# Input layer norm split across the scalar, vector and GpSimd engines, with an earlier first weight split and finer tensor-engine waits at the kernel's start

A Trainium2 kernel in raw Bass, reviewed for correctness before it was run.

## The reference

~~~python
import math
import jax, jax.numpy as jnp
from jax import lax
import numpy as np
D_MODEL = 2048
BATCH = 1
SEQ = 256
DEPTH = 1
CHUNK = 64
N_META = 16
LEFT_PAD = CHUNK - N_META
Q_BLOCK = 128
MLA_HEADS = 16
Q_LORA = 512
KV_LORA = 512
QK_NOPE = 128
QK_ROPE = 64
V_HEAD = 128
MLA_WIDTH = MLA_HEADS * V_HEAD
MLA_SCALE = (QK_NOPE + QK_ROPE) ** -0.5
RET_HEADS = 8
RET_DK = 256
RET_DV = 256
RET_WIDTH = RET_HEADS * RET_DV
ROPE_BASE = 10000.0
IN_SIZES = (Q_LORA, KV_LORA, QK_ROPE, RET_HEADS * RET_DK, RET_HEADS * RET_DK, RET_WIDTH, RET_WIDTH, D_MODEL, D_MODEL)
IN_WIDTH = sum(IN_SIZES)
N_GROUPS = 4
EXPERTS_PER_GROUP = 8
N_EXPERTS = N_GROUPS * EXPERTS_PER_GROUP
TOP_K = 2
D_FF_EXPERT = 512
MOE_BLOCK = 128
ALPHA = (2.0 * DEPTH) ** 0.25
BETA = (8.0 * DEPTH) ** -0.25
LN_EPS = 1e-5
kernel_name = 'hybrid_mla_retention_hmoe_deepnorm'
def layer_norm(x, g, b):
    xf = x.astype(jnp.float32)
    mu = jnp.mean(xf, -1, keepdims=True)
    var = jnp.mean(jnp.square(xf - mu), -1, keepdims=True)
    y = (xf - mu) * lax.rsqrt(var + LN_EPS) * g.astype(jnp.float32) + b.astype(jnp.float32)
    return y.astype(x.dtype)
def rms_norm(x, g):
    xf = x.astype(jnp.float32)
    y = xf * lax.rsqrt(jnp.mean(jnp.square(xf), -1, keepdims=True) + LN_EPS) * g.astype(jnp.float32)
    return y.astype(x.dtype)
def rope_tables(pos, dim):
    inv = ROPE_BASE ** (-jnp.arange(0, dim, 2, dtype=jnp.float32) / dim)
    ang = pos.astype(jnp.float32)[:, None] * inv[None, :]
    return jnp.cos(ang), jnp.sin(ang)
def apply_rope(x, cos, sin):
    xf = x.astype(jnp.float32)
    x1, x2 = jnp.split(xf, 2, axis=-1)
    return jnp.concatenate([x1 * cos - x2 * sin, x2 * cos + x1 * sin], axis=-1).astype(x.dtype)
def split_columns(t, sizes):
    outs, start = [], 0
    for s in sizes:
        outs.append(t[..., start:start + s])
        start += s
    return outs
def mla_branch(c_q, c_kv, k_r, w_uq, w_ukv, cq_g, ckv_g, cos, sin, valid, cid):
    bn, lp, _ = c_q.shape
    q = (rms_norm(c_q, cq_g) @ w_uq).reshape(bn, lp, MLA_HEADS, QK_NOPE + QK_ROPE)
    q_nope = q[..., :QK_NOPE]
    q_rope = apply_rope(q[..., QK_NOPE:], cos[:, None, :], sin[:, None, :])
    kv = (rms_norm(c_kv, ckv_g) @ w_ukv).reshape(bn, lp, MLA_HEADS, QK_NOPE + V_HEAD)
    k_nope, v = kv[..., :QK_NOPE], kv[..., QK_NOPE:]
    k_rope = apply_rope(k_r, cos, sin)
    nb = lp // Q_BLOCK
    def to_blocks(t):
        return t.reshape(bn, nb, Q_BLOCK, *t.shape[2:]).swapaxes(0, 1)
    def attend(args):
        qn, qr, qcid = args
        s = (jnp.einsum('bqhd,bkhd->bhqk', qn, k_nope) + jnp.einsum('bqhd,bkd->bhqk', qr, k_rope)).astype(jnp.float32) * MLA_SCALE
        mask = valid[None, :] & (cid[None, :] <= qcid[:, None])
        s = jnp.where(mask[None, None], s, -1e30)
        p = jax.nn.softmax(s, axis=-1).astype(v.dtype)
        return jnp.einsum('bhqk,bkhd->bqhd', p, v)
    o = lax.map(attend, (to_blocks(q_nope), to_blocks(q_rope), cid.reshape(nb, Q_BLOCK)))
    return o.swapaxes(0, 1).reshape(bn, lp, MLA_WIDTH)
def retention_branch(q, k, v, g, gn_g, cos, sin):
    bn, lp, _ = q.shape
    q = apply_rope(q.reshape(bn, lp, RET_HEADS, RET_DK), cos[:, None, :], sin[:, None, :]).astype(jnp.float32)
    k = apply_rope(k.reshape(bn, lp, RET_HEADS, RET_DK), cos[:, None, :], sin[:, None, :]).astype(jnp.float32) * (RET_DK ** -0.5)
    v = v.reshape(bn, lp, RET_HEADS, RET_DV).astype(jnp.float32)
    log_gamma = jnp.log(1.0 - 2.0 ** (-5.0 - jnp.arange(RET_HEADS, dtype=jnp.float32)))
    j = jnp.arange(CHUNK, dtype=jnp.float32)
    diff = j[:, None] - j[None, :]
    intra = jnp.where(diff[None] >= 0, jnp.exp(jnp.maximum(diff, 0.0)[None] * log_gamma[:, None, None]), 0.0)
    xi = jnp.exp((j + 1.0)[:, None] * log_gamma[None, :])
    zeta = jnp.exp((CHUNK - 1.0 - j)[:, None] * log_gamma[None, :])
    gamma_chunk = jnp.exp(CHUNK * log_gamma)
    nc = lp // CHUNK
    def chunks(t):
        return t.reshape(bn, nc, CHUNK, RET_HEADS, t.shape[-1]).swapaxes(0, 1)
    def step(state, inp):
        qc, kc, vc = inp
        s = jnp.einsum('bnhd,bmhd->bhnm', qc, kc) * intra[None]
        o = jnp.einsum('bhnm,bmhe->bnhe', s, vc) + jnp.einsum('bnhd,bhde->bnhe', qc, state) * xi[None, :, :, None]
        state = state * gamma_chunk[None, :, None, None] + jnp.einsum('bmhd,bmhe->bhde', kc * zeta[None, :, :, None], vc)
        return state, o
    state0 = jnp.zeros((bn, RET_HEADS, RET_DK, RET_DV), jnp.float32)
    _, o = lax.scan(step, state0, (chunks(q), chunks(k), chunks(v)))
    o = o.swapaxes(0, 1).reshape(bn, lp, RET_HEADS, RET_DV)
    mu = jnp.mean(o, -1, keepdims=True)
    var = jnp.mean(jnp.square(o - mu), -1, keepdims=True)
    o = ((o - mu) * lax.rsqrt(var + LN_EPS)).reshape(bn, lp, RET_WIDTH) * gn_g.astype(jnp.float32)
    return (jax.nn.silu(g.astype(jnp.float32)) * o).astype(g.dtype)
def mixer_stage(h, w_in, w_uq, w_ukv, cq_g, ckv_g, ret_gn_g, w_pa, w_pb, w_out):
    bn, length, _ = h.shape
    lp = -(-(LEFT_PAD + length) // Q_BLOCK) * Q_BLOCK
    hp = jnp.pad(h, ((0, 0), (LEFT_PAD, lp - LEFT_PAD - length), (0, 0)))
    proj = hp @ w_in
    c_q, c_kv, k_r, rq, rk, rv, rg, ga, gb = split_columns(proj, IN_SIZES)
    idx = jnp.arange(lp)
    cid = idx // CHUNK
    valid = (idx >= LEFT_PAD) & (idx < LEFT_PAD + length)
    pos = idx - LEFT_PAD
    cos_a, sin_a = rope_tables(pos, QK_ROPE)
    cos_b, sin_b = rope_tables(pos, RET_DK)
    o_a = mla_branch(c_q, c_kv, k_r, w_uq, w_ukv, cq_g, ckv_g, cos_a, sin_a, valid, cid)
    o_b = retention_branch(rq, rk, rv, rg, ret_gn_g, cos_b, sin_b)
    sl = slice(LEFT_PAD, LEFT_PAD + length)
    merged = jax.nn.sigmoid(ga[:, sl]) * (o_a[:, sl] @ w_pa) + jax.nn.sigmoid(gb[:, sl]) * (o_b[:, sl] @ w_pb)
    return merged @ w_out
def grouped_expert_ffn(xf, e_id, w1, w3, w2):
    n_tok, d = xf.shape
    n_assign = e_id.shape[0]
    n_blocks = -(-n_assign // MOE_BLOCK) + N_EXPERTS
    cap = n_blocks * MOE_BLOCK
    order = jnp.argsort(e_id)
    e_sorted = e_id[order]
    counts = jnp.bincount(e_id, length=N_EXPERTS)
    starts = jnp.cumsum(counts) - counts
    padded = (counts + MOE_BLOCK - 1) // MOE_BLOCK * MOE_BLOCK
    p_end = jnp.cumsum(padded)
    p_start = p_end - padded
    slot_sorted = (p_start[e_sorted] + jnp.arange(n_assign) - starts[e_sorted]).astype(jnp.int32)
    slot = jnp.zeros((n_assign,), jnp.int32).at[order].set(slot_sorted)
    tok_of_slot = jnp.full((cap,), n_tok, jnp.int32).at[slot].set(jnp.arange(n_assign, dtype=jnp.int32) // TOP_K)
    x_slots = jnp.concatenate([xf, jnp.zeros((1, d), xf.dtype)], axis=0)[tok_of_slot].reshape(n_blocks, MOE_BLOCK, d)
    blk_e = jnp.minimum(jnp.searchsorted(p_end, jnp.arange(n_blocks) * MOE_BLOCK, side='right'), N_EXPERTS - 1)
    def ffn(args):
        xb, e = args
        return (jax.nn.silu(xb @ w1[e]) * (xb @ w3[e])) @ w2[e]
    y = lax.map(ffn, (x_slots, blk_e)).reshape(cap, d)
    return y[slot]
def hier_moe(h, w_group, b_group, w_expert, b_expert, w1, w3, w2):
    bn, length, d = h.shape
    n_tok = bn * length
    xf = h.reshape(n_tok, d)
    tok = jnp.arange(n_tok)
    g_logits = (xf @ w_group).astype(jnp.float32)
    g_sel = jnp.argmax(g_logits + b_group.astype(jnp.float32), axis=-1)
    g_prob = jax.nn.softmax(g_logits, axis=-1)[tok, g_sel]
    e_logits = (xf @ w_expert).astype(jnp.float32).reshape(n_tok, N_GROUPS, EXPERTS_PER_GROUP)[tok, g_sel]
    e_bias = b_expert.astype(jnp.float32).reshape(N_GROUPS, EXPERTS_PER_GROUP)[g_sel]
    _, e_local = lax.top_k(e_logits + e_bias, TOP_K)
    e_w = jax.nn.softmax(jnp.take_along_axis(e_logits, e_local, axis=-1), axis=-1) * g_prob[:, None]
    e_id = (g_sel[:, None] * EXPERTS_PER_GROUP + e_local).reshape(-1).astype(jnp.int32)
    y = grouped_expert_ffn(xf, e_id, w1, w3, w2)
    out = jnp.einsum('nkd,nk->nd', y.reshape(n_tok, TOP_K, d), e_w.astype(y.dtype))
    return out.reshape(bn, length, d)
def setup_inputs(seed: int = 0) -> dict:
    key = jax.random.key(seed)
    ks = jax.random.split(key, 24)
    f32 = jnp.float32
    def nrm(k, shape, scale):
        return jax.random.normal(k, shape, f32) * scale
    return {
        'x': nrm(ks[0], (BATCH, SEQ, D_MODEL), 1.0),
        'meta': nrm(ks[1], (N_META, D_MODEL), 1.0),
        'ln_in_g': 1.0 + nrm(ks[2], (D_MODEL,), 0.02),
        'ln_in_b': nrm(ks[3], (D_MODEL,), 0.02),
        'w_in': nrm(ks[4], (DEPTH, D_MODEL, IN_WIDTH), D_MODEL ** -0.5),
        'w_uq': nrm(ks[5], (DEPTH, Q_LORA, MLA_HEADS * (QK_NOPE + QK_ROPE)), Q_LORA ** -0.5),
        'w_ukv': nrm(ks[6], (DEPTH, KV_LORA, MLA_HEADS * (QK_NOPE + V_HEAD)), KV_LORA ** -0.5),
        'cq_g': 1.0 + nrm(ks[7], (DEPTH, Q_LORA), 0.02),
        'ckv_g': 1.0 + nrm(ks[8], (DEPTH, KV_LORA), 0.02),
        'ret_gn_g': 1.0 + nrm(ks[9], (DEPTH, RET_WIDTH), 0.02),
        'w_pa': nrm(ks[10], (DEPTH, MLA_WIDTH, D_MODEL), BETA * MLA_WIDTH ** -0.5),
        'w_pb': nrm(ks[11], (DEPTH, RET_WIDTH, D_MODEL), BETA * RET_WIDTH ** -0.5),
        'w_out': nrm(ks[12], (DEPTH, D_MODEL, D_MODEL), BETA * D_MODEL ** -0.5),
        'ln1_g': 1.0 + nrm(ks[13], (DEPTH, D_MODEL), 0.02),
        'ln1_b': nrm(ks[14], (DEPTH, D_MODEL), 0.02),
        'w_group': nrm(ks[15], (DEPTH, D_MODEL, N_GROUPS), D_MODEL ** -0.5),
        'b_group': nrm(ks[16], (DEPTH, N_GROUPS), 0.01),
        'w_expert': nrm(ks[17], (DEPTH, D_MODEL, N_EXPERTS), D_MODEL ** -0.5),
        'b_expert': nrm(ks[18], (DEPTH, N_EXPERTS), 0.01),
        'w1': nrm(ks[19], (DEPTH, N_EXPERTS, D_MODEL, D_FF_EXPERT), D_MODEL ** -0.5),
        'w3': nrm(ks[20], (DEPTH, N_EXPERTS, D_MODEL, D_FF_EXPERT), D_MODEL ** -0.5),
        'w2': nrm(ks[21], (DEPTH, N_EXPERTS, D_FF_EXPERT, D_MODEL), BETA * D_FF_EXPERT ** -0.5),
        'ln2_g': 1.0 + nrm(ks[22], (DEPTH, D_MODEL), 0.02),
        'ln2_b': nrm(ks[23], (DEPTH, D_MODEL), 0.02),
    }
def reference(x, meta, ln_in_g, ln_in_b, w_in, w_uq, w_ukv, cq_g, ckv_g, ret_gn_g, w_pa, w_pb, w_out, ln1_g, ln1_b, w_group, b_group, w_expert, b_expert, w1, w3, w2, ln2_g, ln2_b):
    bn = x.shape[0]
    h = jnp.concatenate([jnp.broadcast_to(meta[None].astype(x.dtype), (bn, N_META, D_MODEL)), x], axis=1)
    h = layer_norm(h, ln_in_g, ln_in_b)
    for l in range(DEPTH):
        mix = mixer_stage(h, w_in[l], w_uq[l], w_ukv[l], cq_g[l], ckv_g[l], ret_gn_g[l], w_pa[l], w_pb[l], w_out[l])
        h = layer_norm(ALPHA * h + mix, ln1_g[l], ln1_b[l])
        ffn = hier_moe(h, w_group[l], b_group[l], w_expert[l], b_expert[l], w1[l], w3[l], w2[l])
        h = layer_norm(ALPHA * h + ffn, ln2_g[l], ln2_b[l])
    return h[:, N_META:]
_drawn_inputs = setup_inputs
def setup_inputs(seed=0):
    import zlib
    import numpy as np
    out = dict(_drawn_inputs(seed))
    spreads = {}
    factors = {'w_uq': 2.671,
     'cq_g': 8.0,
     'ckv_g': 8.0,
     'ret_gn_g': 32.166,
     'b_expert': 16.603,
     'ln2_g': 22.495,
     'ln2_b': 22.981,
     'b_group': 40.806}
    for name, (base, spread) in spreads.items():
        noise = np.random.default_rng([zlib.crc32(name.encode()), seed]).standard_normal(out[name].shape)
        drawn = base * np.exp(spread * noise) if base else spread * noise
        out[name] = __import__('jax').numpy.asarray(drawn.astype(out[name].dtype))
    for name, factor in factors.items():
        out[name] = (out[name] * factor).astype(out[name].dtype)
    return out
~~~

## The kernel before

This version passed the check below.

Parts that the change does not touch are left out, as marked.

~~~python
from contextlib import ExitStack
import concourse.bass as bass
from concourse import mybir
F32 = mybir.dt.float32
F32R = mybir.dt.float32r
I32 = mybir.dt.int32
U32 = mybir.dt.uint32
ALU = mybir.AluOpType
ACT = mybir.ActivationFunctionType
AXX = mybir.AxisListType.X
P = 128
D_MODEL = 2048
KD = D_MODEL // P
N_META = 16
SEQ = 256
TT = SEQ // P
LT = N_META + SEQ
X0, X1 = N_META, N_META + P
EPS = 1e-5
ALPHA = 2.0 ** 0.25
H_MLA, NOPE, ROPE, VH = 16, 128, 64, 128
RANK = 512
KR = RANK // P
MLA_SCALE = (NOPE + ROPE) ** -0.5
MLA_PAIRS = H_MLA // 2
H_RET, DK = 8, 256
RET_PAIRS = H_RET // 2
C_CQ, C_CKV, C_KR = 0, 512, 1024
LAT_BANK, SS_BANK = (0, 4), (6, 5)
C_RQ = C_KR + ROPE
C_RK, C_RV, C_RG = C_RQ + 2048, C_RQ + 4096, C_RQ + 6144
C_GA, C_GB = C_RQ + 8192, C_RQ + 10240
N_GROUPS, PER_GROUP = 4, 8
N_EXP = N_GROUPS * PER_GROUP
FF = 512
KF = FF // P
SLOTS = 64
ROUNDS = SEQ // SLOTS
U = 2048
RING1 = 4
RING2 = 8
HELD = 4
N_CKV = 0
N_CQ = N_CKV + 4
N_KR = N_CQ + 4
N_KV = N_KR + 1
N_Q = N_KV + MLA_PAIRS
N_GA = N_Q + MLA_PAIRS
N_PA = N_GA + 16
N_RET = N_PA + 16
N_GB = N_RET + 16 * RET_PAIRS
N_OUT = N_GB + 32
N_UNITS = N_OUT + 16
# ... lines 54 to 68 left out
def moe_trunk(nc, ins, out):
# ... lines 70 to 78 left out
    def sem(name):
        return ctx.enter_context(nc.semaphore(name))
    with ctx:
# ... lines 82 to 131 left out
        K0 = 204800
        ident = place("ident", [P, P], K0)
        rot = place("rot", [P, P], K0 + 512)
        ones = place("ones", [P, P], K0 + 1024)
        cos_b = place("cos_b", [P, LT], K0 + 2560)
        sin_b = place("sin_b", [P, LT], K0 + 3648)
        kr = place("kr", [P, LT], K0 + 4736)
        rowmask = place("rowmask", [1, P], K0 + 5824)
        rowmask_r = place("rowmask_r", [1, P], K0 + 5824, F32R)
        ones_r = place("ones_r", [1, 64], 203904, F32R)
        lngb = place("lngb", [P, 2, KD], K0 + 6336)
        lng, lnb = lngb[:, 0, :], lngb[:, 1, :]
        cg = place("cg", [P, 2, KR], K0 + 6464)
        gng = place("gng", [P, KD], K0 + 6496)
        bst = place("bst", [P, 3, 4, 6], K0 + 6560)
        mv = place("mv", [P, 3, 2], K0 + 6848)
        var = place("var", [P, 4], K0 + 6880)
        rstd = place("rstd", [P, 4], K0 + 6912)
        half = place("half", [P, 4], K0 + 6944)
        gst = place("gst", [P, TT, 6], K0 + 6976)
        gmv = place("gmv", [P, 2, TT, 2], K0 + 7040)
        marks = place("marks", [P, 8], K0 + 7808)
        gap = place("gap", [P, 1], K0 + 7072 + 512)
        grow = place("grow", [2 * KD, P], K0 + 7072)
        nmu0 = place("nmu0", [P, TT], K0 + 7776)
        rs0 = place("rs0", [P, TT], K0 + 7840)
        xr = place("xr", [P, TT, D_MODEL], 98304)
        gr = place("gr", [P, 2, D_MODEL], 114688)
        ps = ctx.enter_context(nc.psum_tensor("ps", [P, 8, 512], F32))
        s_const = sem("s_const")
        s_x = [sem(f"s_x{t}") for t in range(TT + 1)]
        s_msk = sem("s_msk")
        s_raw = [sem(f"s_raw{i}") for i in range(RING1)]
        s_wh = sem("s_wh")
        s_wl = sem("s_wl")
        s_wused = sem("s_wused")
        s_half = sem("s_half")
        s_var = sem("s_var")
        s_rstd = sem("s_rstd")
        s_xn = sem("s_xn")
        s_tr = sem("s_tr")
        s_hv = sem("s_hv")
        s_hh = sem("s_hh")
        s_hl = sem("s_hl")
        s_lat = sem("s_lat")
        s_ss = sem("s_ss")
        s_sv = sem("s_sv")
        s_sq = sem("s_sq")
        s_cn = sem("s_cn")
        s_ch = sem("s_ch")
        s_cl = sem("s_cl")
        s_krc = sem("s_krc")
        s_krot = sem("s_krot")
        s_kr = sem("s_kr")
        s_gt0 = sem("s_gt0")
        s_gc0 = sem("s_gc0")
        s_gst = sem("s_gst")
        s_rd = sem("s_rd")
        s_rx = [sem(f"s_rx{j}") for j in range(4)]
        s_dve = sem("s_dve")
        s_qc = sem("s_qc")
        s_kc = sem("s_kc")
# ... lines 194 to 221 left out
        w_pa, w_pb, w_out = ins["w_pa"][0], ins["w_pb"][0], ins["w_out"][0]
        def rows(w, u, c0, width=512):
            return w[512 * u:512 * (u + 1), bass.ds(c0, width)].rearrange("(k p) n -> p k n", p=P)
        def unit_view(t, slot, width=512):
            return t[:, slot, 0:4 * width].rearrange("p (k n) -> p k n", k=4)
        CONSTS = [(ident[:, :], ins["ident"]), (lng[:, :], ins["ln_in_g"]),
# ... lines 228 to 232 left out
        N_CONST = len(CONSTS)
        XR = (10, 22)
        X_SPLIT = [sum(y not in XR for y in range(x)) for x in range(25)]
        PAIRS = N_EXP // 2
        SCRATCH_ROWS = 2 * SEQ
        OUTSIDE = 4 * SCRATCH_ROWS
# ... lines 239 to 293 left out
        gscr = nc.dram_tensor("gscr", (2, D_MODEL), F32).ap()
        yscr = nc.dram_tensor("yscr", (SCRATCH_ROWS, D_MODEL), F32).ap()
# ... lines 296 to 359 left out
        G_AT = (4, 6, 8, 10, 16, 18, 20, 22)
        FIRST_BANK = (7, 6, 5, 4, 3, 2, 7, 6)
        G_FIRST = (8, 9, 10, 11, 16, 18, 20, 22)
        def sync_experts(sp):
            def load(turn, x, src):
# ... lines 365 to 370 left out
                else:
                    if n == RING2:
                        sp.wait_ge(s_h1, TT)
                        sp.wait_ge(s_lg, 1)
                        sp.dma_start(ln2g[:, :], ins["ln2_g"].broadcast_to([P, D_MODEL])).then_inc(s_ln2, 16)
                    done(sp, turn, x - RING2)
                sp.dma_start(unit_view(raw2, slot2(x)) if len(src.shape) == 3 else raw2[:, slot2(x), :],
# ... lines 378 to 405 left out
            for t in range(TT):
                for r in range(2):
                    sp.dma_start(yrow[:, t, r, :], yscr[SEQ * r + P * t:SEQ * r + P * (t + 1), :]).then_inc(s_y[2 * t + r], 16)
            sp.dma_start(ln2b[:, :], ins["ln2_b"].broadcast_to([P, D_MODEL])).then_inc(s_ln2b, 16)
            rows_out = out[0].rearrange("(t p) d -> p t d", p=P)
            for i in range(2 * TT):
# ... lines 412 to 414 left out
            sp.wait_ge(s_res, 16 * 2 * TT)
        def stage_constants(pool):
            pool.wait_ge(s_m, 9)
            for dst, src in ((ln1g[:, :], ins["ln1_g"].broadcast_to([P, D_MODEL])),
                             (ln1b[:, :], ins["ln1_b"].broadcast_to([P, D_MODEL])),
# ... lines 420 to 424 left out
                             (fold[:, :], ins["fold"]), (order[:, :], ins["order"])):
                pool.dma_start(dst, src).then_inc(s_c2, 16)
            for dst, src in ((g1t, ins["ln1_g"]), (b1t, ins["ln1_b"])):
                pool.dma_start(dst[:, :], src.rearrange("a (k p) -> p (a k)", p=P),
                               allow_slow_non_contiguous=True).then_inc(s_c2, 16)
            nc.gpsimd.iota(tokm[:, :], [[P, TT]], -OUTSIDE, 1,
                           allow_small_or_imprecise_dtypes=True).then_inc(s_tok, 1)
        def pool_experts(pool):
            def scatter(filled, par):
                pool.wait_ge(s_h1, TT)
                pool.wait_ge(s_ye[par], filled)
                pool.indirect_dma_start(yscr[:, :], bass.IndirectOffsetOnAxis(dest[0:SLOTS, par:par + 1], 0),
                                        yall[0:SLOTS, par, :], None, bounds_check=SCRATCH_ROWS - 1,
# ... lines 438 to 442 left out
            pairs(1, PAIRS + 1)
            pool.wait_ge(s_nx, 1)
            more = pool.value_load(nxi[0:1, 0:1], min_val=0, max_val=ROUNDS - 1)
            with pool.If(more > 0):
                pairs(PAIRS + 1, PAIRS * (more + 1) + 1)
            for par in range(2):
                pool.wait_ge(s_scat[par], 16 * PAIRS * (more + 1))
            nc.gpsimd.tensor_tensor(marks[:, 5:6], half[:, 0:1], half[:, 0:1], ALU.mult).then_inc(s_all, 1)
        def scalar_experts(act):
            def hi(turn, x):
                if x % 24 in XR:
                    return
# ... lines 455 to 459 left out
                nc.scalar.activation(wh2[:, x % HELD, :], raw2[:, slot2(x), :], ACT.Copy).then_inc(s_wh2, 1)
            def gathered(g, par, q, bank=None):
                act.wait_ge(s_gt, 8 * g + q + 1)
                nc.scalar.activation(xg[:, par, 2 * q:2 * q + 2, :, :],
# ... lines 464 to 472 left out
            def outputs(turn, x, j, par, before_):
                done(act, turn, x)
                need(act, s_scat[par], 16 * before_)
                nc.scalar.activation(yall[0:SLOTS, par, :].rearrange("p (b c) -> p b c", b=4), ps[0:SLOTS, 2:6, :],
                                     ACT.Copy, scale=wsc[0:SLOTS, par:par + 1]).then_inc(s_yc, 1)
            def pair(turn, par, first=False, early=None):
                for x in body(first):
                    k = step(x, first)
# ... lines 481 to 499 left out
                    for q in range(8):
                        if k == (G_FIRST if first else G_AT)[q]:
                            gathered(turn + 1, 1 - par, q)
            def one_round(turn, early=None):
                if not early:
                    for x in range(HELD):
# ... lines 506 to 535 left out
            act.wait_ge(s_acc, 1)
            nc.scalar.activation(yrow[:, 0, 0, :], acc[:, 0, :], ACT.Identity, accum_out=mv[:, 0, 0:1]).then_inc(s_sum, 1)
            act.wait_ge(s_mean, 1)
            nc.scalar.activation(yrow[:, 0, 1, :], acc[:, 0, :], ACT.Square, bias=negmu[:, 0:1],
                                 accum_out=mv[:, 0, 1:2]).then_inc(s_sq2, 1)
        def vector_experts(dve, own):
            for t in range(TT):
                s = nc.vector.bn_aggr(mv[:, t, :], bst[:, t, :, :].rearrange("p a b -> p (a b)"))
            own.after(s)
            nc.vector.tensor_scalar_add(var[:, 0:2], mv[:, 0:2, 1], EPS).then_inc(s_var, 1)
            own.after(nc.vector.tensor_scalar_mul(negmu[:, :], mv[:, 0:2, 0], -1.0))
            dve.wait_ge(s_c2, 16 * 12)
# ... lines 548 to 551 left out
            own.after(s)
            dve.wait_ge(s_rstd, 2 * RET_PAIRS + 4)
            def stream(t):
                nc.vector.scalar_tensor_tensor(mrg[:, t, :], mrg[:, t, :], rstd[:, t:t + 1], ln1b[:, :], ALU.mult,
                                               ALU.add).then_inc(s_h1, 1)
            def stream_rest(t):
                dve.wait_ge(s_xh1, t + 1)
                nc.vector.tensor_tensor(xl1[:, t, :, :], mrg[:, t, :].rearrange("q (p k) -> q k p", k=KD),
                                        xh1[:, t, :, :].bitcast(F32), ALU.subtract).then_inc(s_xl1, 1)
            def lo(turn, x):
                if x % 24 in XR:
                    return
                dve.wait_ge(s_wh2, split_units(turn, x) + 1)
                nc.vector.tensor_tensor(wl2[:, slot2(x), :], raw2[:, slot2(x), :], wh2[:, x % HELD, :].bitcast(F32),
                                        ALU.subtract).then_inc(s_wl2, 1)
            for t in range(TT):
                stream(t)
# ... lines 569 to 577 left out
            G, E = N_GROUPS, N_EXP
# ... lines 579 to 617 left out
            def combine_weights():
                own.after(nc.vector.tensor_reduce(rs[:, 2:4], gl, AXX, ALU.max))
                nc.vector.tensor_tensor(eg[:, :, :], gl, b3(rs[:, 2:4], G), ALU.subtract).then_inc(s_r1, 1)
                dve.wait_ge(s_mxr, 1)
                for k, oh in enumerate((oh1, oh2)):
# ... lines 623 to 625 left out
                nc.vector.tensor_tensor(ex[:, :, 0], rs[:, 10:12], rs[:, 14:16], ALU.subtract)
                nc.vector.tensor_tensor(ex[:, :, 1], rs[:, 12:14], rs[:, 14:16], ALU.subtract).then_inc(s_r1, 1)
                dve.wait_ge(s_mxt, 1)
                own.after(nc.vector.tensor_reduce(nxf[:, 0:1], ps[0:1, 5, 0:P], AXX, ALU.max))
# ... lines 630 to 657 left out
            def hidden(j, par, before_):
# ... lines 659 to 671 left out
                nc.vector.tensor_tensor(hx[:, :, SLOTS:2 * SLOTS], hv[:, :, :], hx[:, :, 0:SLOTS].bitcast(F32),
                                        ALU.subtract).then_inc(s_hxl, 1)
            def output_rest(j, par):
                dve.wait_ge(s_yc, j + 1)
                y = yall[0:SLOTS, par, :].rearrange("p (b c) -> p b c", b=4)
                nc.vector.scalar_tensor_tensor(y, ps[SLOTS:P, 2:6, :], wsc[SLOTS:P, par:par + 1], y, ALU.mult,
                                               ALU.add).then_inc(s_ye[par], 1)
            def pair(turn, p, first=False, early=None):
                for x in body(first):
                    k = step(x, first)
# ... lines 682 to 696 left out
                    if k == 19:
                        output_rest(2 * turn, 0)
            def one_round(turn, early=None):
                if not early:
                    for x in range(HELD):
# ... lines 702 to 735 left out
            dve.wait_ge(s_sum, 1)
            nc.vector.tensor_scalar_mul(negmu[:, 0:1], mv[:, 0, 0:1], -1.0 / D_MODEL).then_inc(s_mean, 1)
            collect(1, 1)
            dve.wait_ge(s_acc, 2)
# ... lines 740 to 745 left out
            dve.wait_ge(s_sq2, 1)
            nc.vector.tensor_scalar(var[:, 0:1], mv[:, 0, 1:2], 1.0 / D_MODEL, EPS, ALU.mult, ALU.add).then_inc(s_var, 1)
            dve.wait_ge(s_ln2, 16)
            for t in range(TT):
                s = nc.vector.scalar_tensor_tensor(acc[:, t, :], acc[:, t, :], negmu[:, t:t + 1], ln2g[:, :],
                                                   ALU.add, ALU.mult)
                if t == 0:
                    fin.after(s)
                    dve.wait_ge(s_ln2b, 16)
                    dve.wait_ge(s_rstd, 2 * RET_PAIRS + 5)
                    for c in range(2):
                        normal(0, c)
# ... lines 758 to 760 left out
        def tensor_experts(pe, turn_stream, logits):
# ... lines 762 to 832 left out
            def pair(turn, par, first=False, early=False):
                for x in body(first):
# ... lines 835 to 850 left out
                    if early and k == 8:
                        pe.wait_ge(s_mxr, 1)
                        nc.tensor.transpose(ps[0:1, 5, 0:P], rs[:, 18:19], ident[:, :]).then_inc(s_mxt, 1)
                    if k == 16 and early:
                        pe.wait_ge(s_nx, 1)
# ... lines 856 to 920 left out
        def _(sp):
            def load(n, turn, dst, src):
                need(sp, s_wused, n - RING1 + 1 + 4 * turn if n >= RING1 or not isinstance(turn, int) or turn else 0)
                sp.dma_start(dst, src).then_inc(s_raw[n % RING1], 16)
            def job(n, turn, w, c0):
                for u in range(4):
                    load(n + u, turn, unit_view(raw1, (n + u) % RING1), rows(w, u, c0))
            sp.dma_start(xme[:, :], ins["meta"]).then_inc(s_x[TT], 16)
            for t in range(TT):
                sp.dma_start(xin[:, t, :], ins["x"][0, P * t:P * (t + 1), :]).then_inc(s_x[t], 16)
            job(N_CKV, 0, w_in, C_CKV)
            sp.wait_ge(s_gc0, 1)
# ... lines 933 to 941 left out
            for g in range(MLA_PAIRS):
# ... lines 943 to 947 left out
                for to, at, width in ((0, 0, head), (head + ROPE, head, NOPE), (head, head + NOPE, ROPE)):
                    sp.dma_start(dst[:, :, to:to + width], src[:, :, at:at + width]).then_inc(s_raw[n % RING1], 16)
            with sp.Fori(1, 4 + 1) as i:
                job(N_GA, i - 1, w_in, C_GA + 512 * i - 512)
# ... lines 952 to 972 left out
        def _(act):
            def hi(n, turn=0):
                landed = 16 * (n // RING1 + 1 + turn + more_loads(n))
                act.wait_ge(s_raw[n % RING1], landed)
# ... lines 977 to 979 left out
            def affine(b):
                act.wait_ge(s_tr, b + 1)
                need(act, s_hl, b - 3)
                nc.scalar.activation(ht_tmp[:, b % 4, :], ps[:, b % 4, 0:LT], ACT.Identity, bias=lnb[:, b:b + 1],
                                     scale=lng[:, b:b + 1]).then_inc(s_hv, 1)
            def latents(j, last):
                act.wait_ge(s_wused, last + 1)
# ... lines 987 to 1002 left out
                nc.scalar.activation(qro[:, 2 * g + 1, :], ps[:, b + 1, 0:SEQ], ACT.Copy).then_inc(s_qc, 1)
                nc.scalar.activation(qn[:, 2 * g:2 * g + 2, :], ps[:, b, :].rearrange("p (a q) -> p a q", a=2),
                                     ACT.Copy).then_inc(s_qc, 1)
            def softmax(h):
                act.wait_ge(s_mx, h + 1)
                need(act, s_pt, h - 1)
                for t, (c0, c1) in enumerate(((0, KT0), (KT0, KT0 + KT1))):
                    e = nc.scalar.activation(prob[:, h % 2, c0:c1], ps[:, 4 + h % 2, c0:c1], ACT.Exp,
                                             bias=amax[:, h % 2, t:t + 1], scale=MLA_SCALE,
                                             accum_out=asum[:, h % 2, t:t + 1])
                e.then_inc(s_ex, 1)
            def transposed(h):
                act.wait_ge(s_pt, h + 1)
                need(act, s_pv, h - 1)
                nc.scalar.activation(pt[:, h % 2, :], ps[:, 4 + h % 2, 0:3 * P], ACT.Copy)
                nc.scalar.activation(ptm[:, h % 2, :], ps[0:N_META, 6 + h % 2, SEQ:2 * SEQ],
                                     ACT.Copy).then_inc(s_ptc, 1)
            def sigmoid_a(c):
                act.wait_ge(s_wused, N_GA + 4 * (c + 1))
                b = 2 * (c % 2)
                nc.scalar.activation(mrg[:, :, 512 * c:512 * (c + 1)], ps[:, b:b + 2, :], ACT.Sigmoid).then_inc(s_g, 1)
            act.wait_ge(s_const, 16 * N_CONST)
            act.wait_ge(s_gt0, 1)
            nc.scalar.activation(grow[:, :], ps[0:2 * KD, 7, 0:P], ACT.Copy).then_inc(s_gc0, 1)
            for b in range(8):
                affine(b)
                if b in (3, 7):
                    hi(b // 4)
            for n in range(N_GA):
                if n == N_CQ:
                    latents(1, N_CQ - 1)
                if n == N_CQ + 1:
                    root(1, 1)
                if n == N_KR:
                    latents(0, N_KR - 1)
                if n == N_KV:
                    act.wait_ge(s_wused, N_KR + 1)
                    nc.scalar.activation(krt[:, :], ps[:, 4, 0:LT], ACT.Copy).then_inc(s_krc, 1)
                    root(0, 2)
                if N_KV < n <= N_Q:
                    key_copy(n - N_KV - 1)
                if n > N_Q:
                    query_copy(n - N_Q - 1)
                hi(n + 2)
                if n < 2:
                    for b in range(4 * n + 8, 4 * n + 12):
                        affine(b)
                if n == 2:
                    nc.scalar.activation(rowmask_r[:, :], rowmask[:, :], ACT.Copy)
# ... lines 1052 to 1068 left out
            def values(g, x):
# ... lines 1070 to 1072 left out
                else:
                    nc.scalar.activation(vnm[:, :], ps[0:N_META, 6, :], ACT.Copy).then_inc(s_vn, 1)
            def ret_gate(g):
                act.wait_ge(s_wused, N_RET + 16 * (g + 1))
# ... lines 1077 to 1102 left out
            with act.Fori(1, 4) as i:
                gates(i)
            for b in range(KD):
                act.wait_ge(s_mt, b + 1)
                nc.scalar.activation(oth[:, b, :], ps[:, b % 8, 0:SEQ], ACT.Copy).then_inc(s_mth, 1)
            def turned(j):
                act.wait_ge(s_yt, j + 1)
                act.wait_ge(s_rd, 4)
                nc.scalar.activation(yt[:, 4 * j:4 * j + 4, :],
                                     ps[:, 2 * j:2 * j + 2, :].rearrange("p b (k q) -> p (b k) q", k=2),
                                     ACT.Copy).then_inc(s_ytc, 1)
            for k in range(14):
                hi(N_OUT + k + 2)
            for j in range(4):
                turned(j)
            scalar_experts(act)
        @block.vector
        def _(dve):
            own = Chain(dve, s_dve)
            def lo(n, turn=0):
                dve.wait_ge(s_wh, n + 1 + 4 * turn)
                c = 4 * unit_width(n)
                nc.vector.tensor_tensor(wl[:, n % RING1, 0:c], raw1[:, n % RING1, 0:c],
                                        wh[:, n % RING1, 0:c].bitcast(F32), ALU.subtract).then_inc(s_wl, 1)
            nc.vector.memset(half[:, :], -0.5).then_inc(s_half, 1)
            for c, s in enumerate((s_oa, s_ob, s_g, s_m)):
                nc.vector.memset(marks[:, c:c + 1], 0.0).then_inc(s, 1)
            own.after(nc.vector.memset(var[:, :], 1.0))
            tiles = ((TT, N_META, xme[:, :]), (0, P, xin[:, 0, :]), (1, P, xin[:, 1, :]))
            def moments(t, r, x):
                dve.wait_ge(s_x[t], 16)
                for c in range(4):
                    s = nc.vector.bn_stats(bst[0:r, t, c, :], x[:, 512 * c:512 * (c + 1)])
                own.after(s)
                own.after(nc.vector.bn_aggr(mv[0:r, t, :], bst[0:r, t, :, :].rearrange("p a b -> p (a b)")))
                nc.vector.tensor_scalar_add(var[0:r, t:t + 1], mv[0:r, t, 1:2], EPS).then_inc(s_var, 1)
            def normalise(i, t, r, x):
                dve.wait_ge(s_rstd, i + 1)
                nc.vector.tensor_scalar(x, x, mv[0:r, t, 0:1], rstd[0:r, t:t + 1], ALU.subtract,
                                        ALU.mult).then_inc(s_xn, 1)
            moments(*tiles[0])
            moments(*tiles[1])
            normalise(0, *tiles[0])
            normalise(1, *tiles[1])
            moments(*tiles[2])
            normalise(2, *tiles[2])
            def split_input(b):
                dve.wait_ge(s_hv, b + 1)
                nc.vector.tensor_scalar_mul(hth[:, b, :], ht_tmp[:, b % 4, :], 1.0).then_inc(s_hh, 1)
                dve.wait_ge(s_hh, b + 1)
                nc.vector.tensor_tensor(htl[:, b, :], ht_tmp[:, b % 4, :], hth[:, b, :].bitcast(F32),
                                        ALU.subtract).then_inc(s_hl, 1)
            for b in range(8):
                split_input(b)
                if b in (3, 7):
                    lo(b // 4)
            def mean_square(j, count):
                dve.wait_ge(s_ss, count)
                nc.vector.tensor_scalar(crs[:, j, :], ps[:, SS_BANK[j], 0:LT], 1.0 / RANK, EPS, ALU.mult,
                                        ALU.add).then_inc(s_sv, 1)
            def scale_latents(j, count):
                dve.wait_ge(s_sq, count)
                own.after(nc.vector.reciprocal(crs[:, j, :], crs[:, j, :]))
                for b in range(KR):
                    nc.vector.scalar_tensor_tensor(csq[:, j, b, :], clat[:, j, b, :], cg[:, j, b:b + 1],
                                                   crs[:, j, :], ALU.mult, ALU.mult).then_inc(s_cn, 1)
            def latent_lo(j, count):
                dve.wait_ge(s_ch, count)
                h, l = ((cqh, cql), (ckh, ckl))[j]
                nc.vector.tensor_tensor(l[:, :, :], csq[:, j, :, :], h[:, :, :].bitcast(F32),
                                        ALU.subtract).then_inc(s_cl, 1)
            def rotary_key():
                dve.wait_ge(s_krot, 1)
                own.after(nc.vector.tensor_tensor(krt2[:, :], ps[:, 7, 0:LT], sin_a[:, :], ALU.mult))
                own.after(nc.vector.tensor_tensor(krt[:, :], krt[:, :], cos_a[:, :], ALU.mult))
                nc.vector.tensor_tensor(kr[:, :], krt[:, :], krt2[:, :], ALU.add).then_inc(s_kr, 1)
            def value_copy(g):
                dve.wait_ge(s_wused, N_KV + g + 1)
                b, c = 4 * (g % 2), 2 * VH * g
                nc.vector.tensor_copy(vx[:, :, c:c + 2 * VH], ps[:, b + 2, :].rearrange("p (t c) -> p t c", t=TT))
                nc.vector.tensor_copy(vm[:, c:c + 2 * VH], ps[0:N_META, b + 3, 0:2 * VH]).then_inc(s_vc, 1)
            def rotary_queries(g):
                dve.wait_ge(s_rotd, g + 1)
# ... lines 1186 to 1203 left out
            def store_head(h):
                dve.wait_ge(s_pv, h + 1)
                src = ps[:, 6 + h % 2, 0:SEQ]
                own.after(nc.vector.tensor_scalar_mul(oth[:, h, :], src, 1.0))
                nc.vector.tensor_tensor(otl[:, h, :], src, oth[:, h, :].bitcast(F32), ALU.subtract).then_inc(s_oa, 1)
            def merge_a(c):
                dve.wait_ge(s_wused, N_PA + 4 * (c + 1))
# ... lines 1211 to 1258 left out
            def gates(turn, first=False):
                for k in range(8):
# ... lines 1261 to 1263 left out
                    if k == 7:
                        dve.wait_ge(s_g, 4 + turn + 2)
                        merge_b(turn)
            def rope(dst, banks, width, c0, done):
                x1, x2 = banks
                cb = cos_b[:, c0:LT].unsqueeze(1).broadcast_to([P, 2, width])
# ... lines 1270 to 1298 left out
            def head_norm(g, a):
                dve.wait_ge(s_rstd, 4 + 2 * g + a)
                if a == 0:
                    dve.wait_ge(s_sil, g + 1)
# ... lines 1303 to 1309 left out
            def store_retained(g, a):
# ... lines 1311 to 1318 left out
                nc.vector.tensor_tensor(otl[:, blk, :], obt[:, :, :], oth[:, blk, :].bitcast(F32),
                                        ALU.subtract).then_inc(s_ob, 1)
            def silu(g):
                dve.wait_ge(s_sig, g + 1)
# ... lines 1323 to 1362 left out
            for b in range(KD):
                dve.wait_ge(s_mth, b + 1)
                nc.vector.tensor_tensor(otl[:, b, :], ps[:, b % 8, 0:SEQ], oth[:, b, :].bitcast(F32),
                                        ALU.subtract).then_inc(s_mtl, 1)
            def residual(j):
                dve.wait_ge(s_rx[j], 48)
# ... lines 1369 to 1388 left out
            def router_sums():
                G = N_GROUPS + N_EXP
                dve.wait_ge(s_c2, 16 * 12)
                for c, v in ((1, b1t), (0, g1t)):
                    own.after(nc.vector.tensor_tensor(gwr[:, :, :], wr[:, :, :],
                                                      v[:, :].unsqueeze(2).broadcast_to([P, KD, G]), ALU.mult))
                    m = nc.vector.tensor_reduce(wsum[:, c, :], gwr[:, :, :].rearrange("p k n -> p n k"), AXX, ALU.add)
                    if c:
                        own.after(m)
                m.then_inc(s_ws, 1)
            for k in range(14):
                lo(N_OUT + k + 2)
                if k % 4 == 1:
                    residual(k // 4)
                if k % 4 == 0 and k:
                    copy_out(k // 4 - 1)
                if k == 2:
                    router_sums()
                if k == 6:
                    dve.wait_ge(s_wsp, 1)
                    nc.vector.tensor_copy(wsumb[:, :, :], ps[:, 7, 0:2 * (N_GROUPS + N_EXP)].rearrange(
                        "p (a n) -> p a n", a=2)).then_inc(s_wsc, 1)
            copy_out(3)
            vector_experts(dve, own)
        @block.gpsimd
        def _(pool):
            for dst, src in CONSTS:
                pool.dma_start(dst, src).then_inc(s_const, 16)
            pool.wait_ge(s_half, 1)
            def inverse_roots(count, c0, c1):
                pool.wait_ge(s_var, count)
                nc.gpsimd.tensor_tensor(rstd[:, c0:c1], var[:, c0:c1], half[:, c0:c1], ALU.pow).then_inc(s_rstd, 1)
            inverse_roots(1, TT, TT + 1)
            inverse_roots(2, 0, 1)
            inverse_roots(3, 1, 2)
            with pool.Fori(0, RET_PAIRS) as i:
                inverse_roots(2 * i + 4, 0, 2)
                inverse_roots(2 * i + 5, 2, 4)
            stage_constants(pool)
            inverse_roots(2 * RET_PAIRS + 4, 0, 4)
            pool_experts(pool)
            inverse_roots(2 * RET_PAIRS + 5, 0, 2)
        @block.tensor
        def _(pe):
            def t_unit(n, turn, u, banks, c0=0, width=LT):
                need(pe, s_wl, n + 1 + 4 * turn)
                for k in range(4):
                    for b, (bank, col, opens) in enumerate(banks):
                        c = 512 * k + P * b
                        for j, (w, s) in enumerate(((wh, hth), (wh, htl), (wl, hth))):
                            m = nc.tensor.matmul(ps[:, bank, col:col + width], w[:, n % RING1, c:c + P],
                                                 s[:, 4 * u + k, c0:c0 + width],
                                                 start=opens and u == 0 and k == 0 and j == 0,
                                                 stop=u == 3 and k == 3 and j == 2, skip_group_check=True)
                m.then_inc(s_wused, 1)
            def n_unit(n, turn, u, bank, srcs, c0, between=None):
                sh, sl = srcs
                need(pe, s_wl, n + 1 + 4 * turn)
                for k in range(4):
                    if k and between:
                        between(4 * u + k - 1)
                    for t in range(TT):
                        c = c0 + P * t
                        for j, (s, w) in enumerate(((sh, wh), (sh, wl), (sl, wh))):
                            m = nc.tensor.matmul(ps[:, bank + t, :], s[:, 4 * u + k, c:c + P],
                                                 w[:, n % RING1, 512 * k:512 * (k + 1)],
                                                 start=u == 0 and k == 0 and j == 0,
                                                 stop=u == 3 and k == 3 and j == 2, skip_group_check=True)
                m.then_inc(s_wused, 1)
            def turn_input(b):
                need(pe, s_hv, b - 3)
                nc.tensor.transpose(ps[:, b % 4, 0:X0], xme[:, P * b:P * (b + 1)], ident[0:N_META, 0:N_META])
                for t in range(TT):
                    m = nc.tensor.transpose(ps[:, b % 4, X0 + P * t:X0 + P * (t + 1)],
                                            xin[:, t, P * b:P * (b + 1)], ident[:, :])
                m.then_inc(s_tr, 1)
            def square_sums(j, count):
                pe.wait_ge(s_lat, count)
                for b in range(KR):
                    m = nc.tensor.matmul(ps[:, SS_BANK[j], 0:LT], ones[:, :], csq[:, j, b, :],
                                         start=b == 0, stop=b == KR - 1)
                m.then_inc(s_ss, 1)
            pe.wait_ge(s_const, 16 * N_CONST)
            nc.tensor.transpose(ps[0:2 * KD, 7, 0:P], lngb[:, :, :].rearrange("p a k -> p (a k)"),
                                ident[:, :]).then_inc(s_gt0, 1)
            pe.wait_ge(s_xn, 3)
            for b in range(8):
                turn_input(b)
            for u in range(4):
                if u == 0:
                    pe.wait_ge(s_gc0, 1)
                pe.wait_ge(s_hl, 4 * u + 4)
                t_unit(N_CKV + u, 0, u, [(4 + b, 0, True) for b in range(4)])
                if u < 2:
                    for b in range(4 * u + 8, 4 * u + 12):
                        turn_input(b)
            for u in range(4):
                t_unit(N_CQ + u, 0, u, [(b, 0, True) for b in range(4)])
                if u == 0:
                    square_sums(1, 1)
            pe.wait_ge(s_wl, N_KR + 1)
            for k in range(KD):
                for j, (w, s) in enumerate(((wh, hth), (wh, htl), (wl, hth))):
                    m = nc.tensor.matmul(ps[:, 4, 0:LT], w[:, N_KR % RING1, P * k:P * (k + 1)], s[:, k, :],
                                         start=k == 0 and j == 0, stop=k == KD - 1 and j == 2)
            m.then_inc(s_wused, 1)
            square_sums(0, 2)
            pe.wait_ge(s_krc, 1)
            nc.tensor.matmul(ps[:, 7, 0:LT], rot[:, :], krt[:, :], start=True, stop=True).then_inc(s_krot, 1)
            def keys(g):
                n = N_KV + g
                pe.wait_ge(s_wl, n + 1)
                need(pe, s_kc, g - 1)
                if g == 1:
                    pe.wait_ge(s_sv, 2)
                for a in range(2):
                    for k in range(4):
                        c = 512 * k + 256 * a
                        for j, (w, s) in enumerate(((wh, ckh), (wh, ckl), (wl, ckh))):
                            nc.tensor.matmul(ps[:, 4 * (g % 2) + a, 0:LT], w[:, n % RING1, c:c + NOPE], s[:, k, :],
                                             start=k == 0 and j == 0, stop=k == 3 and j == 2)
# ... lines 1510 to 1619 left out
            def gates(turn, first=False):
# ... lines 1621 to 1633 left out
                for u in range(4):
                    pe.wait_ge(s_ob, 2 * RET_PAIRS + 1 if u == 3 or not first else 2 * RET_PAIRS - 1)
                    n_unit(N_GB + 4 + u, 2 * turn, u, 2, (oth, otl), 0)
            def ret_values(g, x):
# ... lines 1638 to 1722 left out
            for b in range(KD):
# ... lines 1724 to 1727 left out
                m.then_inc(s_mt, 1)
            pe.wait_ge(s_mtl, KD)
            def turn_stream(j):
                pe.wait_ge(s_co, 2 * j + 2)
# ... lines 1732 to 1765 left out
_INS = ['x', 'meta', 'ln_in_g', 'ln_in_b', 'w_in', 'w_uq', 'w_ukv', 'cq_g', 'ckv_g', 'ret_gn_g', 'w_pa', 'w_pb',
        'w_out', 'ln1_g', 'ln1_b', 'w_group', 'b_group', 'w_expert', 'b_expert', 'w1', 'w3', 'w2', 'ln2_g', 'ln2_b']
def tables(np):
# ... lines 1769 to 1776 left out
    out["cos_a"], out["sin_a"] = np.tile(c, (4, 1)), np.tile(s, (4, 1))
# ... lines 1778 to 1801 left out
    out["slots"] = np.tile(np.concatenate([slot, slot])[None], (P, 1))
    out["before"] = np.triu(np.ones((P, P), f), 1)
    out["order"] = np.tile(np.arange(N_EXP, dtype=f)[None], (P, 1))
    out["fold"] = np.concatenate([np.eye(SLOTS, dtype=f)] * 2, 0)
    return out
def kernel(**inputs):
# ... lines 1808 to 1817 left out
    for name, a in given.items():
        a = _np.ascontiguousarray(a)
        arrays[f"in_{name}_dram"] = a
        args[name] = nc.dram_tensor(f"in_{name}_dram", a.shape, _mybir.dt.from_np(a.dtype), kind="ExternalInput").ap()
    out = nc.dram_tensor("out_0_dram", (1, SEQ, D_MODEL), F32, kind="ExternalOutput").ap()
# ... lines 1823 to 1826 left out
~~~

## The change

The change shortens the kernel's opening. The scalar engine now normalises the meta rows and the first token tile as `x * rstd + (-mean * rstd)`, with the bias column computed on GpSimd. The vector engine takes all three sets of moments first and then normalises only the second token tile, in two halves. The tensor engine starts transposing the meta rows and first tile before the second tile is ready, the first weight unit is split earlier, and the first projection waits for each 128-row block of the split input separately.

~~~diff
--- before.py
+++ after.py
@@ -153,8 +153,10 @@
         marks = place("marks", [P, 8], K0 + 7808)
         gap = place("gap", [P, 1], K0 + 7072 + 512)
         grow = place("grow", [2 * KD, P], K0 + 7072)
         nmu0 = place("nmu0", [P, TT], K0 + 7776)
+        negm = place("negm", [P, TT + 1], K0 + 7872)
+        nmr = place("nmr", [P, TT + 1], K0 + 7904)
         rs0 = place("rs0", [P, TT], K0 + 7840)
         xr = place("xr", [P, TT, D_MODEL], 98304)
         gr = place("gr", [P, 2, D_MODEL], 114688)
         ps = ctx.enter_context(nc.psum_tensor("ps", [P, 8, 512], F32))
@@ -168,8 +170,11 @@
         s_half = sem("s_half")
         s_var = sem("s_var")
         s_rstd = sem("s_rstd")
         s_xn = sem("s_xn")
+        s_nmr = sem("s_nmr")
+        s_xa = sem("s_xa")
+        s_tab = sem("s_tab")
         s_tr = sem("s_tr")
         s_hv = sem("s_hv")
         s_hh = sem("s_hh")
         s_hl = sem("s_hl")
@@ -1020,15 +1025,21 @@
             def sigmoid_a(c):
                 act.wait_ge(s_wused, N_GA + 4 * (c + 1))
                 b = 2 * (c % 2)
                 nc.scalar.activation(mrg[:, :, 512 * c:512 * (c + 1)], ps[:, b:b + 2, :], ACT.Sigmoid).then_inc(s_g, 1)
+            act.wait_ge(s_half, 1)
+            nc.scalar.activation(marks[:, 6:7], half[:, 0:1], ACT.Identity).then_inc(s_tab, 1)
+            for i, (c, r, x) in enumerate(((TT, N_META, xme[:, :]), (0, P, xin[:, 0, :]))):
+                act.wait_ge(s_nmr, i + 1)
+                nc.scalar.activation(x, x, ACT.Identity, bias=nmr[0:r, c:c + 1], scale=rstd[0:r, c:c + 1]).then_inc(s_xa, 1)
+            hi(0)
             act.wait_ge(s_const, 16 * N_CONST)
             act.wait_ge(s_gt0, 1)
             nc.scalar.activation(grow[:, :], ps[0:2 * KD, 7, 0:P], ACT.Copy).then_inc(s_gc0, 1)
             for b in range(8):
                 affine(b)
-                if b in (3, 7):
-                    hi(b // 4)
+                if b == 7:
+                    hi(1)
             for n in range(N_GA):
                 if n == N_CQ:
                     latents(1, N_CQ - 1)
                 if n == N_CQ + 1:
@@ -1126,37 +1137,37 @@
                                         wh[:, n % RING1, 0:c].bitcast(F32), ALU.subtract).then_inc(s_wl, 1)
             nc.vector.memset(half[:, :], -0.5).then_inc(s_half, 1)
             for c, s in enumerate((s_oa, s_ob, s_g, s_m)):
                 nc.vector.memset(marks[:, c:c + 1], 0.0).then_inc(s, 1)
+            nc.vector.memset(negm[:, :], 0.0)
             own.after(nc.vector.memset(var[:, :], 1.0))
             tiles = ((TT, N_META, xme[:, :]), (0, P, xin[:, 0, :]), (1, P, xin[:, 1, :]))
             def moments(t, r, x):
                 dve.wait_ge(s_x[t], 16)
                 for c in range(4):
                     s = nc.vector.bn_stats(bst[0:r, t, c, :], x[:, 512 * c:512 * (c + 1)])
                 own.after(s)
                 own.after(nc.vector.bn_aggr(mv[0:r, t, :], bst[0:r, t, :, :].rearrange("p a b -> p (a b)")))
+                nc.vector.tensor_scalar_mul(negm[0:r, t:t + 1], mv[0:r, t, 0:1], -1.0)
                 nc.vector.tensor_scalar_add(var[0:r, t:t + 1], mv[0:r, t, 1:2], EPS).then_inc(s_var, 1)
-            def normalise(i, t, r, x):
-                dve.wait_ge(s_rstd, i + 1)
-                nc.vector.tensor_scalar(x, x, mv[0:r, t, 0:1], rstd[0:r, t:t + 1], ALU.subtract,
+            for tile in tiles:
+                moments(*tile)
+            dve.wait_ge(s_rstd, 3)
+            for c in range(2):
+                h = slice(D_MODEL // 2 * c, D_MODEL // 2 * (c + 1))
+                nc.vector.tensor_scalar(xin[:, 1, h], xin[:, 1, h], mv[:, 1, 0:1], rstd[:, 1:2], ALU.subtract,
                                         ALU.mult).then_inc(s_xn, 1)
-            moments(*tiles[0])
-            moments(*tiles[1])
-            normalise(0, *tiles[0])
-            normalise(1, *tiles[1])
-            moments(*tiles[2])
-            normalise(2, *tiles[2])
+            lo(0)
             def split_input(b):
                 dve.wait_ge(s_hv, b + 1)
                 nc.vector.tensor_scalar_mul(hth[:, b, :], ht_tmp[:, b % 4, :], 1.0).then_inc(s_hh, 1)
                 dve.wait_ge(s_hh, b + 1)
                 nc.vector.tensor_tensor(htl[:, b, :], ht_tmp[:, b % 4, :], hth[:, b, :].bitcast(F32),
                                         ALU.subtract).then_inc(s_hl, 1)
             for b in range(8):
                 split_input(b)
-                if b in (3, 7):
-                    lo(b // 4)
+                if b == 7:
+                    lo(1)
             def mean_square(j, count):
                 dve.wait_ge(s_ss, count)
                 nc.vector.tensor_scalar(crs[:, j, :], ps[:, SS_BANK[j], 0:LT], 1.0 / RANK, EPS, ALU.mult,
                                         ALU.add).then_inc(s_sv, 1)
@@ -1417,10 +1428,12 @@
             pool.wait_ge(s_half, 1)
             def inverse_roots(count, c0, c1):
                 pool.wait_ge(s_var, count)
                 nc.gpsimd.tensor_tensor(rstd[:, c0:c1], var[:, c0:c1], half[:, c0:c1], ALU.pow).then_inc(s_rstd, 1)
-            inverse_roots(1, TT, TT + 1)
-            inverse_roots(2, 0, 1)
+            for i, c in enumerate((TT, 0)):
+                inverse_roots(i + 1, c, c + 1)
+                pool.wait_ge(s_rstd, i + 1)
+                nc.gpsimd.tensor_tensor(nmr[:, c:c + 1], negm[:, c:c + 1], rstd[:, c:c + 1], ALU.mult).then_inc(s_nmr, 1)
             inverse_roots(3, 1, 2)
             with pool.Fori(0, RET_PAIRS) as i:
                 inverse_roots(2 * i + 4, 0, 2)
                 inverse_roots(2 * i + 5, 2, 4)
@@ -1429,11 +1442,13 @@
             pool_experts(pool)
             inverse_roots(2 * RET_PAIRS + 5, 0, 2)
         @block.tensor
         def _(pe):
-            def t_unit(n, turn, u, banks, c0=0, width=LT):
+            def t_unit(n, turn, u, banks, c0=0, width=LT, ready=None):
                 need(pe, s_wl, n + 1 + 4 * turn)
                 for k in range(4):
+                    if ready is not None:
+                        pe.wait_ge(s_hl, ready + k + 1)
                     for b, (bank, col, opens) in enumerate(banks):
                         c = 512 * k + P * b
                         for j, (w, s) in enumerate(((wh, hth), (wh, htl), (wl, hth))):
                             m = nc.tensor.matmul(ps[:, bank, col:col + width], w[:, n % RING1, c:c + P],
@@ -1455,14 +1470,17 @@
                                                  start=u == 0 and k == 0 and j == 0,
                                                  stop=u == 3 and k == 3 and j == 2, skip_group_check=True)
                 m.then_inc(s_wused, 1)
             def turn_input(b):
+                turn_first(b)
+                turn_second(b)
+            def turn_first(b):
                 need(pe, s_hv, b - 3)
                 nc.tensor.transpose(ps[:, b % 4, 0:X0], xme[:, P * b:P * (b + 1)], ident[0:N_META, 0:N_META])
-                for t in range(TT):
-                    m = nc.tensor.transpose(ps[:, b % 4, X0 + P * t:X0 + P * (t + 1)],
-                                            xin[:, t, P * b:P * (b + 1)], ident[:, :])
-                m.then_inc(s_tr, 1)
+                nc.tensor.transpose(ps[:, b % 4, X0:X1], xin[:, 0, P * b:P * (b + 1)], ident[:, :])
+            def turn_second(b):
+                pe.wait_ge(s_xn, 1 if b < KD // 2 else 2)
+                nc.tensor.transpose(ps[:, b % 4, X1:LT], xin[:, 1, P * b:P * (b + 1)], ident[:, :]).then_inc(s_tr, 1)
             def square_sums(j, count):
                 pe.wait_ge(s_lat, count)
                 for b in range(KR):
                     m = nc.tensor.matmul(ps[:, SS_BANK[j], 0:LT], ones[:, :], csq[:, j, b, :],
@@ -1470,16 +1488,19 @@
                 m.then_inc(s_ss, 1)
             pe.wait_ge(s_const, 16 * N_CONST)
             nc.tensor.transpose(ps[0:2 * KD, 7, 0:P], lngb[:, :, :].rearrange("p a k -> p (a k)"),
                                 ident[:, :]).then_inc(s_gt0, 1)
-            pe.wait_ge(s_xn, 3)
-            for b in range(8):
+            pe.wait_ge(s_xa, 2)
+            for b in range(4):
+                turn_first(b)
+            for b in range(4):
+                turn_second(b)
+            for b in range(4, 8):
                 turn_input(b)
             for u in range(4):
                 if u == 0:
                     pe.wait_ge(s_gc0, 1)
-                pe.wait_ge(s_hl, 4 * u + 4)
-                t_unit(N_CKV + u, 0, u, [(4 + b, 0, True) for b in range(4)])
+                t_unit(N_CKV + u, 0, u, [(4 + b, 0, True) for b in range(4)], ready=4 * u)
                 if u < 2:
                     for b in range(4 * u + 8, 4 * u + 12):
                         turn_input(b)
             for u in range(4):
~~~

## The check

The check is the build for the chip, then a run in the instruction-level simulator with its race detector on. The run must end, and the outputs must be finite and agree with the reference within bounds. The ways it can end:

A. it passes
B. a data race: two accesses to the same memory (SBUF, PSUM or DRAM) that nothing orders, a PSUM bank conflict among them
C. a semaphore race: a wait that different increments can meet, or an increment or clear that is not ordered with a wait and can change what the wait sees
D. deadlock or hang: instructions wait on each other for ever, whether the build finds the cycle, the simulator stops, or the run times out
E. NaN or inf turns up in an output or on the way
F. wrong values: finite, but they differ from the reference by more than the check allows
G. a read of memory that was never written or still holds another tile's data, or an access out of bounds
H. the build refuses the kernel: no space, an operand or instruction that the hardware rules do not allow, or a check of the builder such as low-precision accumulation
I. the chip stops the program with an error

## The review, before the run

**New columns `negm` and `nmr`.** The vector engine zeroes `negm`. It then waits on the later `own.after(nc.vector.memset(var[:, :], 1.0))`, so the memset is finished before any moment is stored. `moments` writes `negm[0:r, t:t + 1]` after the waited `bn_aggr` and before the `var` write that raises `s_var`, so `s_var >= count` covers both.

GpSimd raises `s_rstd`, waits `pool.wait_ge(s_rstd, i + 1)`, multiplies, and raises `s_nmr`. The order is TT then 0 in the moments, in GpSimd's loop and in the scalar loop, so counts 1 and 2 name the right columns. For the meta column, rows 16 to 127 hold 0 and 1.0, so nothing unwritten is read.

**Addresses.** `marks` ends at K0+7840 and `rs0` holds 7840 to 7848. `negm` holds 7872 to 7884 and `nmr` 7904 to 7916, which ends below about 208 KiB. None of the tensors shown overlaps them. Placements for later phases are not all visible, but the new columns are dead after the first microseconds, and later writers are ordered through `s_hv` and `s_tr`.

**`xme` and `xin[:, 0]`.** DMA, then `s_x`, then bn_stats, then `s_var`, then GpSimd, then `s_nmr`, then the in-place scalar write, then `s_xa`. The tensor engine waits `pe.wait_ge(s_xa, 2)` before the first `turn_first`. While the scalar engine rewrites tile 0, the vector engine reads only `xin[:, 1]`.

**`xin[:, 1]`.** `dve.wait_ge(s_rstd, 3)` orders `rstd[:, 1:2]`, and `mv` was waited on. Half 0 covers columns 0 to 1023, exactly blocks 0 to 7. `turn_second` waits for 1 when b < 8 and for 2 otherwise. `s_xn` now ends at 2, and no visible wait asks for 3.

**Later use of `rstd` and `var`.** `s_rstd` and `s_var` still reach 3 in this phase, so the `2 * i + 4` and `4 + 2 * g + a` counts hold. GpSimd's next write to `rstd[:, 0:2]` needs `s_var >= 4`. The vector engine raises that long after `s_hv`, which follows the scalar reads in order.

**PSUM.** `turn_first(0..3)` fills banks 0 to 3 with nothing to wait for. `s_tr` rises only in `turn_second(b)`, so `affine(b)` reads a complete bank. Block 4 returns to bank 0 after `need(pe, s_hv, 1)`. Bank 7 is still protected by `pe.wait_ge(s_gc0, 1)` before the first `t_unit`. The three transposes per bank use disjoint columns, as before.

**Finer waits.** `ready=4*u` gives waits for 4u+1 to 4u+4, one before each k reads `hth` and `htl` block 4u+k. At u = 3 the last is 16, so later units need no new wait. `ready=0` is handled by `is not None`.

**Deadlock.** This is the place that deserves the least trust, because `hi(0)` and `lo(0)` moved.
- Scalar: `s_half`, `s_nmr` 1 and 2, `s_raw[0]`, and only then `s_const` and `s_gt0`.
- SP issues units 0 to 3 before it waits on `s_gc0`, so `hi(0)` gets its data.
- Vector: three moments with no wait on the scalar or tensor engine, then `s_rstd` 3, then `lo(0)` needing `s_wh` 1.
- The tensor engine raises `s_gt0` before it waits on `s_xa`, which the scalar engine raises before it needs `s_gt0`.
- `affine(4)` needs `s_hl` 1, which is `split_input(0)`, after `lo(0)`.

No cycle appears. `hi` and `lo` keep their order n = 0, 1, 2, so `s_wh` and `s_wl` counts keep their meaning. Slot 0 of `wh` and `wl` was already written while most of `xin` was still live, so the earlier write meets no alias.

**Warm-up activation.** It reads `half` after `s_half` and writes `marks[:, 6:7]`, a column no visible code uses. `s_tab` has no waiter, which is harmless. Identity without a bias is already used near the end.

**Numerics.** `x*rstd - mu*rstd` differs from `(x-mu)*rstd` by about one fp32 rounding, since the means are small. An expert choice would flip only at a near-exact tie.

**Builder.** Three more semaphores and two small tensors look affordable. `turn_first` and `turn_second` are defined before they are called, and no visible caller of `normalise` remains.

Chances: A 0.90, B 0.03, C 0.01, D 0.02, E 0.005, F 0.015, G 0.01, H 0.01, I 0.00.

Forecast: A

## The result

The version passed the check. It also gave the right result on a Trainium2 chip.

## An earlier try

An earlier version of this change read memory that it had not written, or went out of bounds:

~~~text
RuntimeError: Attempt to read data for sbuf tensor negm_119 (id: 76) accessed memory that's partially uninitialized
~~~

From that version to this one:

~~~diff
--- before.py
+++ after.py
@@ -1132,18 +1132,19 @@
             own = Chain(dve, s_dve)
             def lo(n, turn=0):
                 dve.wait_ge(s_wh, n + 1 + 4 * turn)
                 c = 4 * unit_width(n)
                 nc.vector.tensor_tensor(wl[:, n % RING1, 0:c], raw1[:, n % RING1, 0:c],
                                         wh[:, n % RING1, 0:c].bitcast(F32), ALU.subtract).then_inc(s_wl, 1)
             nc.vector.memset(half[:, :], -0.5).then_inc(s_half, 1)
             for c, s in enumerate((s_oa, s_ob, s_g, s_m)):
                 nc.vector.memset(marks[:, c:c + 1], 0.0).then_inc(s, 1)
+            nc.vector.memset(negm[:, :], 0.0)
             own.after(nc.vector.memset(var[:, :], 1.0))
             tiles = ((TT, N_META, xme[:, :]), (0, P, xin[:, 0, :]), (1, P, xin[:, 1, :]))
             def moments(t, r, x):
                 dve.wait_ge(s_x[t], 16)
                 for c in range(4):
                     s = nc.vector.bn_stats(bst[0:r, t, c, :], x[:, 512 * c:512 * (c + 1)])
                 own.after(s)
                 own.after(nc.vector.bn_aggr(mv[0:r, t, :], bst[0:r, t, :, :].rearrange("p a b -> p (a b)")))
                 nc.vector.tensor_scalar_mul(negm[0:r, t:t + 1], mv[0:r, t, 0:1], -1.0)
~~~

## Which parts matter

Each of these was run through the same check:

- the change without its part at lines 1024 to 1030 (from `act.wait_ge(s_const, 16 * N_CONST)`) of the kernel before: deadlocked ("DeadlockException: Deadlock detected! / simulate(): machine quiescent with 58 timeline(s) still parked — deadlock: /   core 0 I-1147: parked on SemWait { wait: SyncWait { sync_type: semaphore, id: 119, ant_name: Some("s_tr"), wait_mode: sem_ge_imm, wait_value: Some(1), wait_reg: None }, receive_overhead_ns: 8 }")

## Why

**The new bias column `negm`.** `moments(*tiles[0])` writes only 16 rows of column `TT`, because r is `N_META`. GpSimd then reads all 128 rows: `nc.gpsimd.tensor_tensor(nmr[:, c:c + 1], negm[:, c:c + 1], rstd[:, c:c + 1], ALU.mult)`.

The earlier try lacked `nc.vector.memset(negm[:, :], 0.0)` and stopped with "accessed memory that's partially uninitialized". The unwritten rows were 16 to 127 of that column. That memset is the whole printed difference between the two versions, so the two runs decide this point. The matching rows of `var` were already set to 1.0.

**The handshake through the scalar engine.** The order along the chain is as follows.
- `negm` and `var` are written on the vector engine, and the `var` write raises `s_var`.
- GpSimd writes `rstd`, waits `pool.wait_ge(s_rstd, i + 1)`, then writes `nmr` and raises `s_nmr`.
- The scalar engine waits `act.wait_ge(s_nmr, i + 1)`, rewrites `xme` or `xin[:, 0, :]`, and raises `s_xa`.
- The tensor engine waits `pe.wait_ge(s_xa, 2)` before `turn_first(0)`.

All three loops take the columns in the order `TT`, 0, so the counts 1 and 2 name the same tiles everywhere.

The left-out run shows what the last link carries. It kept the old scalar opening, which has no `s_xa` increment at all. In code order, the tensor engine raises `s_gt0`, then stands at `pe.wait_ge(s_xa, 2)`, and only after that comes to `turn_second(0)`, the first raise of `s_tr`. The scalar engine passes `s_gt0`, writes `grow`, and enters `affine(0)`, whose first line is `act.wait_ge(s_tr, b + 1)`.

The report names a wait on `s_tr` with value 1, which is that line at b = 0. The tensor engine waits for an increment no instruction makes, and the scalar engine waits for the tensor engine. The moved `hi(0)` is not the cause. In the old opening it follows `affine(3)`, and on the code shown `affine(0)` to `affine(3)` ask for no positive `s_hl` count.

**The second tile in halves.** Half 0 covers columns 0 to 1023, which are blocks 0 to 7, and `pe.wait_ge(s_xn, 1 if b < KD // 2 else 2)` asks for the second half from block 8 on. Block 8 also comes after the first `t_unit`, whose `s_wl` wait is met by `lo(0)`, and `lo(0)` stands after both halves on the vector engine; so on the code shown the wait for 2 repeats an order that is already there, while the wait for 1 is what holds `turn_second(0)` back.

**Split first weight unit.** `hi(0)` now precedes every `affine`, and `lo(0)` precedes `split_input(0)`. `affine(4)` is the first to need `s_hl`, at 1. By then `hi(0)` has run, so `lo(0)` can finish and `split_input(0)` can follow. Putting `hi(0)` after `affine(4)` while `lo(0)` stayed in front would close a cycle (not run).

**PSUM and block waits.** `turn_first` for b = 0 to 3 writes the first two column ranges of banks 0 to 3. Only `turn_second` raises `s_tr`, so `affine(b)` reads a bank with all three column ranges written. Moving the increment to `turn_first` would let `affine` read columns `X1:LT` too early (not run). The waits `ready + k + 1` with `ready=4 * u` run from 1 to 16, each before its own block of `hth` and `htl` is read.

**Not settled.** No run removes a single wait, so which ones are strictly needed rests on reading. The placements of `wh`, `wl`, `xme` and `xin` are left out above; that nothing aliases rests on the passing run with the race detector. No timing is shown.

## On a chip

The version also gave the right result on a Trainium2 chip, so the usual gap is narrowed, though no count of runs is shown. The Trainium skill's page "GPSIMD Engine Reference" says consecutive Pool instructions are no barrier between the Q7 cores; here, by the code, each core reads back only its own partitions of `rstd`, and a wait on `s_rstd` stands between the two instructions as well.

## The review in hindsight

The forecast was right. Two steps carried it. The first was the row count of the meta column: "rows 16 to 127 hold 0 and 1.0, so nothing unwritten is read". That is the very place where the earlier try failed. The second was the walk through the moved `hi(0)` and `lo(0)`, ending with "`affine(4)` needs `s_hl` 1, which is `split_input(0)`, after `lo(0)`", which shows there is no cycle. The review also placed the raise of `s_gt0` before the wait on `s_xa`, and by the code that wait is where the tensor engine stood in the left-out run.

One step was weaker than it reads: "Slot 0 of `wh` and `wl` was already written while most of `xin` was still live, so the earlier write meets no alias." In the old order `hi(0)` followed `affine(3)`, when blocks 0 to 3 of `xme` and `xin` had already been transposed. "Most" therefore does not cover those first 512 columns, which are live at the new `hi(0)`. The placements are left out above, so the code shown could not close it; the passing run does.

The phrase "dead after the first microseconds" for `negm` and `nmr` likewise had no timing behind it. The ordering given next to it was the real argument.

## What to carry to other kernels

When a short tile keeps its value in a full-height column, compare the rows written with the rows each reader takes; a 16-row write read at 128 rows stopped the earlier try here. When work moves to another engine, find the instruction that raises each new semaphore and confirm that the engine reaches it before any wait that depends on it; with the scalar part left out, nothing raised `s_xa`, and the reported hang was one engine further on, at `s_tr`. When a write moves earlier, ask again which bytes are still live at the new point, since the old order speaks for the old point and not for the new one.
